# A change to a kernel

A Trainium2 kernel in raw Bass. Each change is traced through the code before it is run; then its result is given, and at the end why.

## The inputs

From the reference program:

~~~python
D_MODEL = 1024
BATCH = 1
SEQ = 256
DEPTH = 2
GRID_W = 64
CTX_LEN = 256
HEAD_DIM = 64
MIX_HEADS = D_MODEL // HEAD_DIM
A_Q_HEADS = MIX_HEADS // 2
A_KV_HEADS = A_Q_HEADS // 4
B_Q_HEADS = MIX_HEADS - A_Q_HEADS
B_KV_HEADS = B_Q_HEADS // 4
WINDOW = 128
BLOCK = 128
NA_ROWS = 8
NA_COLS = 16
NA_QCOLS = 16
NA_KCOLS = NA_QCOLS + NA_COLS
C_HEADS = D_MODEL // (2 * HEAD_DIM)
C_V_DIM = 2 * HEAD_DIM
D_FF = 4 * D_MODEL
ROPE_THETA = 10000.0
EPS = 1e-6
A_QW = A_Q_HEADS * HEAD_DIM
A_KVW = A_KV_HEADS * HEAD_DIM
B_QW = B_Q_HEADS * HEAD_DIM
B_KVW = B_KV_HEADS * HEAD_DIM
EVEN_WIDTHS = (A_QW, A_KVW, A_KVW, B_QW, B_KVW, B_KVW)
EVEN_IN = A_QW + 2 * A_KVW + B_QW + 2 * B_KVW
EVEN_OUT = A_QW + B_QW
C_QKW = C_HEADS * 2 * HEAD_DIM
C_VW = C_HEADS * C_V_DIM
ODD_IN = 2 * C_QKW + C_VW
A_HEADS = 6
A_NOPE = 64
A_ROPE = 32
A_V = 64
Q_LORA = 768
KV_LORA = 256
B_HEADS = 6
DILATED_PATTERNS = ((128, 1), (512, 4), (2048, 16))
C_HEADS_2 = 4
IDX_HEADS = 8
IDX_DIM = 64
def setup_inputs(seed=0):
    out = dict(first_inputs(seed))
    for name, value in second_inputs(seed + 1).items():
        if name != "x":
            out[name + "_2"] = value
    return out
def setup_inputs(seed=0):
    import zlib
    import numpy as np
    out = dict(_drawn_inputs(seed))
    spreads = {}
    factors = {'norm1_g': 5.11,
     'a_sink': 8.0,
     'b_rpb': 8.0,
     'lam_q1': 8.0,
     'lam_k1': 3.142,
     'lam_q2': 3.138,
     'subln_g': 6.192,
     'b_ada_2': 5.642,
     'q_norm_g_2': 8.0,
     'kv_norm_g_2': 8.0}
    for name, (base, spread) in spreads.items():
        noise = np.random.default_rng([zlib.crc32(name.encode()), seed]).standard_normal(out[name].shape)
        drawn = base * np.exp(spread * noise) if base else spread * noise
        out[name] = jnp.asarray(drawn.astype(out[name].dtype))
    for name, factor in factors.items():
        out[name] = (out[name] * factor).astype(out[name].dtype)
    return out
~~~

## The kernel

This version passes the check below. Parts that the changes do not touch are left out, as marked.

~~~python
import math
from contextlib import ExitStack
import concourse.bass as bass
import numpy as np
from concourse import mybir
F32 = mybir.dt.float32
F32R = mybir.dt.float32r
ALU = mybir.AluOpType
ACT = mybir.ActivationFunctionType
AX = mybir.AxisListType
P = 128
D = 1024
# ... lines 13 to 27 left out
C_ID, C_ONE, C_RQ, C_RM = 0, 128, 256, 384
# ... lines 29 to 49 left out
def program(nc, wall, aall, const, prm, xin, rpb, ali, out):
    with ExitStack() as top:
# ... lines 52 to 54 left out
        def sem(name):
            if name not in sems:
                sems[name] = top.enter_context(nc.semaphore(name))
            return sems[name]
        ps = top.enter_context(nc.psum_tensor("ps", [P, 8, 512], F32))
# ... lines 60 to 65 left out
        RS = sb("RS", [P, 512])
        VR = sb("VR", [P, 2, 4])
# ... lines 68 to 75 left out
        ident = cst[:, C_ID:C_ID + P]
        ones = cst[:, C_ONE:C_ONE + P]
        E = wk1[:, :, :].rearrange("p (g r) n -> p g r n", g=2)
        PT = wk2[:, :, :].rearrange("p (g r) n -> p g r n", g=2)
        SQ = wk1
        Y = wk2[:, 0:2, :]
        DG = RS[:, :].rearrange("p (g r n) -> p g r n", g=2, r=2)
        OS = RS[:, 0:N].rearrange("p (g n) -> p g n", g=2)
        DS = RS[:, N:2 * N].rearrange("p (g n) -> p g n", g=2)
# ... lines 85 to 95 left out
        s0 = ExitStack()
        Q0 = sb("Q0", [P, 8, 2 * N], F32, s0)
        K0 = sb("K0", [P, 2, 2, 2 * N], F32, s0)
        V0 = sb("V0", [P, 4, N], F32, s0)
        BI = sb("BI", [P, 2, 8, N], F32, s0)
        s0.close()
# ... lines 102 to 118 left out
        QA = sb("QA", [P, 6, N], F32, b2)
        KA = sb("KA", [P, 6, N], F32, b2)
        VA = sb("VA", [P, 2, 384], F32, b2)
        KK = sb("KK", [P, N], F32, b2)
        KI = sb("KI", [P, 2, N], F32, b2)
        AL = sb("AL", [P, 10, 384], F32, b2)
        MO = sb("MO", [P, 2, P], F32, b2)
        WI = sb("WI", [P, 2, 8], F32, b2)
        IX = sb("IX", [P, 384], F32, b2)
        M8 = sb("M8", [P, 16], F32, b2)
        PQ = sb("PQ", [P, 8, N], F32, b2)
        CQh = sb("CQh", [P, 8, N], F32R, b2)
        CQl = sb("CQl", [P, 8, N], F32R, b2)
        b2.close()
        KOFF, KLEN = (0, P), (P, 2 * P)
        class Norm:
            def __init__(self, src, n, T, width, streams, dst, eps=1e-6, keep=None, ready=None,
                         direct=False):
                self.src, self.n, self.T, self.width, self.eps = src, n, T, width, eps
                self.streams = streams
                self.dst = dst
                self.keep = keep
                self.ready = ready
                self.direct = direct
        def adacol(s, v, t):
            return ada[:, s, v, t:t + 1]
        def xt(k, T):
            return X[:, k, 0:T]
        def mod(scale_row, s, v, t0):
            return lambda k: SC[:, scale_row, k:k + 1], lambda k: adacol(s, v, t0 + k)
        Hd = (lambda k: Hh[:, k, :], lambda k: Hl[:, k, :])
        Hdx = (lambda k: Hh[:, k, 0:N], lambda k: Hl[:, k, 0:N])
        Gd = (lambda k: Gh[:, k, :], lambda k: Gl[:, k, :])
        def counted(name, base):
            return lambda k: [(name, base + k + 1)]
        norms = {}
        norms["l0a"] = Norm(xt, 8, 512, D, [(0, *mod(0, 0, 0, 0)), (N, *mod(1, 0, 1, 0))], Hd, direct=True,
                            ready=lambda k: [("x_landed", 16)])
        norms["l0b"] = Norm(xt, 8, 512, D, [(0, *mod(2, 0, 0, 24)), (N, *mod(3, 0, 1, 24))], Hd,
                            ready=counted("out_added", 0))
        norms["l1a"] = Norm(xt, 8, 512, D, [(0, *mod(4, 1, 0, 0)), (N, *mod(5, 1, 1, 0))], Hd,
                            ready=counted("mlp_added", 25))
        norms["l1b"] = Norm(xt, 8, 256, D, [(0, *mod(6, 1, 0, 24))], Hdx, ready=counted("out_added", 8))
        norms["fin"] = Norm(xt, 8, 256, D, [(0, *mod(8, 2, 2, 0))], Gd, ready=counted("mlp_added", 57),
                            keep=(lambda k: X[:, k, 0:N], lambda k: par[:, P_FIN + k:P_FIN + k + 1], None))
        for l in range(2):
            norms[f"q{l}"] = Norm(lambda k, T: PQ[:, k, 0:T], 6, 256, 768,
                                  [(0, lambda k, l=l: par[:, P_QN + 6 * l + k:P_QN + 6 * l + k + 1], None)],
                                  (lambda k: CQh[:, k, :], lambda k: CQl[:, k, :]),
                                  ready=lambda k: [])
# ... lines 169 to 187 stand in the diff
            def __init__(self, T, rope, dst, rest=()):
                self.T, self.rope = T, rope
                self.dst = dst if isinstance(dst, list) else [(slice(0, dst.shape[0]), dst)]
                self.rest = rest
        class Proj:
            outs = 0
            ropes = 0
            def __init__(self, u0, tiles):
                self.u0, self.tiles = u0, tiles
                self.o0, self.r0 = Proj.outs, Proj.ropes
                Proj.outs += len(tiles)
                Proj.ropes += sum(t.rope is not None for t in tiles)
            def rope_index(self, i):
                return self.r0 + sum(t.rope is not None for t in self.tiles[:i])
        def rows(r):
            return slice(64 * r, 64 * r + 64)
        def halves(ap):
            return [(rows(r), ap(r)[rows(r)]) for r in range(2)]
        def l0_tile(i):
            if i < 4:
                return Tile(512, "q", Q0[:, i, 0:N], [(slice(0, P), Q0[:, i, N:2 * N])])
            if i == 4:
                return Tile(512, "q", halves(lambda r: K0[:, 0, r, 0:N]), halves(lambda r: K0[:, 0, r, N:2 * N]))
            if i < 9:
                return Tile(512, None, Q0[:, i - 1, :])
            return Tile(512, None, halves(lambda r: K0[:, 1, r, :]))
        p_l0 = Proj(U_L0, [l0_tile(i) for i in range(L0_FM)])
        V_L0 = Proj.outs
        Proj.outs += 4
        p_l1 = Proj(U_L1, [Tile(256, "q", halves(lambda r, i=i: Q1[:, i, r, :])) for i in range(8)]
                    + [Tile(512, "q", K1[:, i, 0:N], [(slice(0, P), K1[:, i, N:2 * N])]) for i in range(8)])
        def b2_tile(i):
            if i < 3 or 6 <= i < 8:
                n = i if i < 3 else i - 3
                return Tile(256, None, halves(lambda r: QZ[:, n, r, :]))
            return Tile(256, None, KQ[:, i - 3 if i < 6 else i - 5, :])
        V_L1 = Proj.outs
        Proj.outs += 16
        O_IX = []
        p_a, p_b, V_B2, p_g, p_uq, p_uk, V_UV = [], [], [], [], [], [], []
        for l in range(2):
            u = U_B2 + l * B2_UNITS
            p_a.append(Proj(u, [Tile(256, None, PQ[:, i, :]) for i in range(8)] + [Tile(256, "m", KK[0:96, :])]))
            p_b.append(Proj(u + 9, [b2_tile(i) for i in range(B2_FM2)]))
            V_B2.append(Proj.outs)
            Proj.outs += 2
            O_IX.append(Proj.outs)
            Proj.outs += 8
            Proj.outs += 4
            p_g.append(Proj(u + 29, [Tile(256, None, GT[:, i, :]) for i in range(KT)]))
# ... lines 238 to 246 left out
        def two(ap, n):
            return ap[:, None, :].to_broadcast([P, 2, n])
# ... lines 249 to 311 left out
        for l in range(2):
            norms[f"q{l}"].ready = lambda k, l=l: [("proj_out", p_a[l].o0 + 9), ("rope_out", p_a[l].r0 + 1)]
        @block.sync
        def _(sp):
# ... lines 316 to 361 left out
            sp.wait_ge(sem("modded"), norms["ln1"].t0 + 8)
# ... lines 363 to 365 left out
        def _(act):
# ... lines 367 to 380 left out
            def square(n, k):
                for name, value in n.ready(k):
                    act.wait_ge(sem(name), value)
                t = n.t0 + k
                if t >= 4:
                    act.wait_ge(sem("sq_used"), t - 3)
                act.activation(SQ[:, t % 4, 0:n.T], n.src(k, n.T), ACT.Square).then_inc(sem("sq"), 1)
# ... lines 388 to 390 left out
            def his(n):
                for k in range(n.n):
                    act.wait_ge(sem("modded"), n.t0 + k + 1)
                    for c0, _, shift in n.streams:
                        c1 = min(c0 + N, n.T)
                        o, m = n.dst[0](k)[:, c0:c1], M[:, (n.t0 + k) % 2, c0:c1]
# ... lines 397 to 401 left out
            def evac(pr, i):
                t, o = pr.tiles[i], pr.o0 + i
# ... lines 404 to 468 left out
            def mlp(u0, h0, T, g0, n):
                def quarter(it, last=None):
                    for j in range(16):
# ... lines 472 to 479 left out
                        elif last and j > 8:
                            square(last, j - 9)
                    if last:
                        square(last, 7)
# ... lines 484 to 500 left out
            squares(norms["l0a"])
            for g in range(2):
                ada_rows(g)
            his(norms["l0a"])
# ... lines 505 to 514 left out
            out_proj(U_L0_OUT, norms["l0b"])
            his(norms["l0b"])
            mlp(U_L0_MLP, 0, 512, 4, norms["l1a"])
            his(norms["l1a"])
# ... lines 519 to 527 left out
            out_proj(U_L1_OUT, norms["l1b"])
            his(norms["l1b"])
            mlp(U_L1_MLP, 32, 256, 8, norms["fin"])
            his(norms["fin"])
            for l in range(2):
# ... lines 533 to 543 left out
                squares(norms[f"kv{l}"])
# ... lines 545 to 551 left out
                his(norms[f"kv{l}"])
# ... lines 553 to 555 left out
                for c in range(3):
# ... lines 557 to 560 left out
                    if c == 0:
                        act.wait_ge(sem("nlo"), norms[f"kv{l}"].h0 + 2)
# ... lines 563 to 572 left out
                    act.activation(GT[:, i, :], bank, ACT.Copy, scale=0.5).then_inc(sem("proj_out"), 1)
                act.wait_ge(sem("ix_used"), 4 * (l + 1))
                for i in range(6):
                    ahead(u0 + 37 + i)
                    evac(p_uq[l], i)
                ahead(u0 + 43)
                act.wait_ge(sem("w_used"), u0 + 44)
                for i in range(3):
                    bank = ps[:, (p_uk[l] + i) % 4, 0:N]
                    act.activation(KA[0:64, 2 * i, :], bank[0:64, :], ACT.Copy)
                    act.activation(KA[0:64, 2 * i + 1, :], bank[64:128, :], ACT.Copy).then_inc(sem("proj_out"), 1)
                ahead(u0 + 44)
                evac_v(u0 + 44, V_UV[l], [VA[:, t, :] for t in range(2)])
                act.wait_ge(sem("sb_done"), l + 1)
                attend(*J_B2[l])
                for i in range(KT):
                    ahead(u0 + 45 + i)
                squares(norms[f"ln{l}"])
                if l == 0:
                    his(norms["ln0"])
        @block.vector
        def _(dve):
            linked = [0]
            def link(ins):
                linked[0] += 1
                ins.then_inc(sem("dve_link"), 1)
                dve.wait_ge(sem("dve_link"), linked[0])
            def split_lo(u, slot):
                dve.wait_ge(sem("w_hi"), u + 1)
                dve.tensor_tensor(wlo[:, slot, :], raw[:, slot, :], whi[:, slot, :].bitcast(F32), ALU.subtract)\
                   .then_inc(sem("w_lo"), 1)
            def ahead(u):
                if u + AHEAD < UNITS:
                    split_lo(u + AHEAD, (u + AHEAD) % SLOTS)
            def ada_cols(g, s, gl, vecs):
                dve.wait_ge(sem("ada_tr"), g + 1)
                src = ps[:, 7, 0:ADA_N].rearrange("p (c j r) -> p r j c", c=3, j=4)
                for v in vecs:
                    if isinstance(gl, int):
                        dst = ada[:, s, v, 12 * gl:12 * gl + 12]
                        bias = par[:, P_AB + 48 * s + 12 * gl:P_AB + 48 * s + 12 * gl + 12]
                    else:
                        dst = ada[:, s, v, bass.ds(12 * gl, 12)]
                        bias = par[:, bass.ds(12 * gl + (P_AB + 48 * s), 12)]
                    ins = dve.tensor_tensor(dst.rearrange("p (j c) -> p j c", j=4), src[:, v, :, :],
                                            bias.rearrange("p (j c) -> p j c", j=4), ALU.add)
                ins.then_inc(sem("ada_ready"), 1)
            def scale_row(row, s, v, t0, gain):
                src = ada[:, s, v, t0:t0 + 8]
                if gain is None:
                    link(dve.tensor_scalar(SC[:, row, :], src, 1.0, None, ALU.add))
# ... lines 624 to 643 stand in the diff
                    dve.wait_ge(sem("nhi"), n.h0 + k + 1)
                    m = M[:, (n.t0 + k) % 2, :]
                    for c0, _, shift in n.streams:
                        c1 = min(c0 + N, n.T)
                        h, o = n.dst[0](k)[:, c0:c1].bitcast(F32), n.dst[1](k)[:, c0:c1]
                        if n.keep or shift is None:
                            ins = dve.tensor_tensor(o, m[:, c0:c1], h, ALU.subtract)
                        else:
                            ins = dve.scalar_tensor_tensor(o, m[:, c0:c1], shift(k), h, ALU.add, ALU.subtract)
                    ins.then_inc(sem("nlo"), 1)
                dve.wait_ge(sem("spread"), n.idx + 1)
                for k in range(n.n):
                    t = n.t0 + k
                    if n.dst and n.h0 + k > 1:
                        dve.wait_ge(sem("nlo"), n.h0 + max(k - 1, 0))
                    src = n.src(k, n.T)
                    if n.keep:
                        x, g, b = n.keep[0](k), n.keep[1](k), n.keep[2]
                        ins = dve.scalar_tensor_tensor(x, src, g, root[:, 0:n.T], ALU.mult, ALU.mult)
                        if b is not None:
                            link(ins)
                            ins = dve.tensor_scalar(x, x, b(k), None, ALU.add)
                        if n.streams:
                            link(ins)
                            ins = dve.tensor_scalar(M[:, t % 2, 0:n.T], x, n.streams[0][1](k), n.streams[0][2](k),
                                                    ALU.mult, ALU.add)
                    else:
                        for c0, scale, _ in n.streams:
                            c1 = min(c0 + N, n.T)
                            ins = dve.scalar_tensor_tensor(M[:, t % 2, c0:c1], src[:, c0:c1], scale(k), root[:, c0:c1],
                                                           ALU.mult, ALU.mult)
                    ins.then_inc(sem("modded"), 1)
                    if n.dst and k:
                        lo(k - 1)
                if n.dst:
                    lo(n.n - 1)
            def rope(pr, i):
                t = pr.tiles[i]
                r = pr.rope_index(i)
                n, c, s = (128, C_COS, C_SIN) if t.rope == "q" else (96, C_COSM, C_SINM)
                dve.wait_ge(sem("rope_rot"), r + 1)
                if r >= 2:
                    dve.wait_ge(sem("rope_out"), r - 1)
                link(dve.tensor_tensor(wk1[0:n, 2 + r % 2, 0:N], wk1[0:n, r % 2, 0:N], cst[0:n, c:c + N], ALU.mult))
                link(dve.tensor_tensor(wk1[0:n, r % 2, 0:N], ps[0:n, 4 + r % 2, 0:N], cst[0:n, s:s + N], ALU.mult))
                for p, dst in t.dst:
                    ins = dve.tensor_tensor(dst, wk1[p, 2 + r % 2, 0:N], wk1[p, r % 2, 0:N], ALU.add)
                ins.then_inc(sem("rope_out"), 1)
            def steps(pr, lo, hi):
                for i in range(lo, hi):
                    ahead(pr.u0 + i)
                    if i and pr.tiles[i - 1].rope:
                        rope(pr, i - 1)
                if hi == len(pr.tiles) and pr.tiles[-1].rope:
                    rope(pr, hi - 1)
            def attend(j0, j1):
                for s in range(j0, j1 + (6 if jobs[j0].diff else 5)):
                    if j0 <= s - 6 < j1 and jobs[s - 6].diff:
                        g = s - 6
                        dve.wait_ge(sem("sub_hi"), g - j0 + 1)
                        dve.scalar_tensor_tensor(jobs[g].dst[1], ps[:, 5, 0:P], SC[:, 12, 0:1],
                                                 jobs[g].dst[0].bitcast(F32), ALU.mult, ALU.subtract)\
# ... lines 706 to 714 left out
                    if j0 <= s - 4 < j1 and jobs[s - 4].gate is not None:
# ... lines 716 to 719 left out
                        dve.tensor_tensor(MO[:, g % 2, :], ps[:, 6 + g % 2, 0:P], jobs[g].gate, ALU.mult)\
                           .then_inc(sem("o_m"), 1)
                    if s < j1:
# ... lines 723 to 726 left out
                        if j.bias is not None:
                            nb = j.bias.shape[2]
                            w = ps[:, b0:b0 + 2, 0:nb]
                            if j.pre == 1.0:
                                link(dve.tensor_tensor(w, w, j.bias, ALU.add))
                            else:
                                link(dve.scalar_tensor_tensor(w, w, j.pre, j.bias, ALU.mult, ALU.add))
                        link(dve.tensor_reduce(st[:, 0:2], ps[:, b0:b0 + 2, 0:j.nk], AX.X, ALU.max))
                        if j.sink is None:
                            dve.tensor_scalar(st[:, 2:4], st[:, 0:2], -j.post, None, ALU.mult)\
                               .then_inc(sem("m_done"), 1)
                        else:
                            link(dve.scalar_tensor_tensor(st[:, 2:4], st[:, 0:2], -j.post,
                                                          nsink[:, j.sink:j.sink + 2], ALU.mult, ALU.min))
                            dve.tensor_tensor(st[:, 8:10], st[:, 2:4], nsink[:, j.sink:j.sink + 2], ALU.subtract)\
                               .then_inc(sem("m_done"), 1)
                    if j0 <= s - 1 < j1:
# ... lines 744 to 747 left out
                        if j.sink is not None:
                            link(dve.tensor_tensor(st[:, 4:6], st[:, 4:6], st[:, 8:10], ALU.add))
                        link(dve.reciprocal(st[:, 6:8], st[:, 4:6]))
                        if j.diff:
                            link(dve.scalar_tensor_tensor(st[:, 10:11], st[:, 4:5], st[:, 7:8], lam[:, 4:5],
                                                          ALU.mult, ALU.mult))
                            e0, e1 = E[:, g % 2, 0, 0:j.nk], E[:, g % 2, 1, 0:j.nk]
                            ins = dve.scalar_tensor_tensor(e0, e1, st[:, 10:11], e0, ALU.mult, ALU.add)
                        else:
                            if g - 2 >= j0:
                                dve.wait_ge(sem("t_done"), g - 1)
                            for r in range(2):
                                ins = dve.tensor_scalar(DG[:, g % 2, r, :], ident, st[:, 6 + r:7 + r], None, ALU.mult)
# ... lines 761 to 767 left out
            def index_heads(l, p):
                if p == 0:
                    dve.wait_ge(sem("proj_out"), O_IX[l])
                    link(dve.tensor_scalar(WI[:, :, :], V2[:, :, P:P + 8], 8 ** -0.5, None, ALU.mult))
                for h in (2 * p, 2 * p + 1):
                    dve.wait_ge(sem("proj_out"), O_IX[l] + h + 1)
                    for t in range(2):
                        sl = slice(KOFF[t], KOFF[t] + KLEN[t])
                        base = IX[:, sl] if h else cst[:, C_CAU + KOFF[t]:C_CAU + KOFF[t] + KLEN[t]]
                        ins = dve.scalar_tensor_tensor(IX[:, sl], RI(h)[:, sl], WI[:, t, h:h + 1], base,
                                                       ALU.mult, ALU.add)
                    if h % 2 == 0:
                        link(ins)
                ins.then_inc(sem("ix_used"), 1)
                dve.wait_ge(sem("ix_used"), 4 * l + p + 1)
            def topk_round(l, p):
# ... lines 784 to 786 left out
                link(ins)
                for t in range(2):
                    ins = dve.match_replace(ws[t], M8[:, 8 * t:8 * t + 8], ws[t], TAKEN)
                link(ins)
                if p == TOPK // 8 - 1:
                    dve.tensor_scalar(SEL, IX[:, :], -2.0e38, NEG, ALU.is_gt, ALU.mult).then_inc(sem("sel_done"), 1)
            def add_out(u0, o0, add):
                for i in range(KT):
                    ahead(u0 + i)
                    dve.wait_ge(sem("w_used"), u0 + i + 1)
                    add(i, ps[:, i % 4, :]).then_inc(sem("out_added"), 1)
            def gated(s, t0, T):
                def add(i, bank):
                    for v in range(T // N):
                        x = X[:, i, N * v:N * v + N]
                        ins = dve.scalar_tensor_tensor(x, bank[:, N * v:N * v + N], adacol(s, v, t0 + i), x,
                                                       ALU.mult, ALU.add)
                    return ins
                return add
            def mlp(u0, h0, T, s, g0, s_next, vecs):
                with dve.Fori(0, QUARTERS) as it:
                    def lo(j):
                        dve.wait_ge(sem("hid_h"), 8 * it + (h0 + j + 1))
                        dve.tensor_tensor(HIDl[:, j, 0:T], M[:, j % 2, 0:T], HIDh[:, j, 0:T].bitcast(F32),
                                          ALU.subtract).then_inc(sem("hid"), 1)
                    for j in range(16):
                        v = u0 + j + AHEAD
                        split_lo(16 * it + v, v % SLOTS)
                        if j < 8:
                            dve.wait_ge(sem("hid_r"), 8 * it + (h0 + j + 1))
                            dve.wait_ge(sem("hid"), 8 * it + (h0 + j + 1))
                            dve.tensor_tensor(M[:, j % 2, 0:T], Y[:, j % 2, 0:T], Y[:, j % 2, 0:T], ALU.mult)\
                               .then_inc(sem("hid_a"), 1)
                            dve.wait_ge(sem("hid_a"), 8 * it + (h0 + j + 1))
                            lo(j)
                        else:
                            i = j - 8
                            dve.wait_ge(sem("w_used"), 16 * it + (u0 + j + 1))
                            gated(s, 40, T)(i, ps[:, 2 + i % 2, :]).then_inc(sem("mlp_added"), 1)
                    ada_cols(1 * it + g0, s_next, it, vecs)
            dve.memset(scs[:, :, :], 0.0).then_inc(sem("dve_link"), 1)
            linked[0] += 1
            dve.memset(mhalf[:, :], -0.5).then_inc(sem("mhalf_set"), 1)
            dve.memset(lam[:, 5:6], 0.0).then_inc(sem("hid"), 1)
            dve.memset(lam[:, 6:7], 0.0).then_inc(sem("hid"), 1)
            dve.memset(lam[:, 7:8], 0.0).then_inc(sem("mlp_added"), 1)
            dve.wait_ge(sem("silu_e"), 1)
            link(dve.tensor_scalar(stp[:, 1, :, :], stp[:, 0, :, :], 1.0, None, ALU.add))
            link(dve.reciprocal(stp[:, 0, :, :], stp[:, 1, :, :]))
            dve.tensor_tensor(scs[:, :, 0:3], par[:, P_CV:P_CV + 24].rearrange("p (k v) -> p k v", v=3),
                              stp[:, 0, :, :], ALU.mult).then_inc(sem("scs_ready"), 1)
            link(dve.tensor_scalar(nsink[:, :], par[:, P_SINK:P_SINK + 8], -1.0, None, ALU.mult))
            dve.tensor_tensor(lam[:, 0:2], par[:, P_LAM:P_LAM + 2], par[:, P_LAM + 2:P_LAM + 4], ALU.mult)\
               .then_inc(sem("lam_prod"), 1)
            link(dve.tensor_scalar(SC[:, 12, 0:1], par[:, P_SUB:P_SUB + 1], 1.0 - LAM_INIT, None, ALU.mult))
            for u in range(AHEAD):
                split_lo(u, u)
            dve.wait_ge(sem("lam_e"), 1)
# ... lines 845 to 851 stand in the diff
            scale_row(0, 0, 0, 8, P_N1)
            scale_row(1, 0, 1, 8, P_N1)
            modulate(norms["l0a"])
            steps(p_l0, 0, 8)
            ada_cols(2, 0, 2, (0, 1))
            steps(p_l0, 8, L0_FM)
            for h in range(2):
                ahead(U_L0 + L0_FM + h)
            ada_cols(3, 0, 3, (0, 1))
            dve.wait_ge(sem("rpb_done"), 1)
            attend(*J_L0)
            dve.wait_ge(sem("ada_ready"), 4)
            add_out(U_L0_OUT, 0, gated(0, 16, 512))
# ... lines 865 to 871 stand in the diff
            scale_row(4, 1, 0, 8, P_N1 + 8)
# ... lines 873 to 879 stand in the diff
                ahead(U_L1 + L1_FM + v)
# ... lines 881 to 887 stand in the diff
            scale_row(8, 2, 2, 8, None)
            scale_row(9, 2, 2, 32, None)
# ... lines 890 to 908 stand in the diff
                for v in range(6):
                    ahead(u0 + 23 + v)
                    if v >= 2:
                        index_heads(l, v - 2)
                for i in range(KT):
                    ahead(u0 + 29 + i)
                    dve.wait_ge(sem("proj_out"), p_g[l].o0 + i + 1)
                    dve.scalar_tensor_tensor(GT[:, i, :], PQ[:, i, :], 1.0, GT[:, i, :], ALU.add, ALU.mult)
                    topk_round(l, i)
                steps(p_uq[l], 0, 6)
                ahead(u0 + 43)
                ahead(u0 + 44)
                if l == 0:
                    dve.wait_ge(sem("ali_landed"), 16)
                dve.wait_ge(sem("sb_done"), l + 1)
                attend(*J_B2[l])
                def add(i, bank, l=l):
                    x = X[:, i, 0:N]
                    link(dve.tensor_scalar(x, x, ALPHA, None, ALU.mult))
                    return dve.scalar_tensor_tensor(x, bank[:, 0:N], SC[:, 10 + l, i:i + 1], x, ALU.mult, ALU.add)
                add_out(u0 + 45, 16 + 8 * l, add)
                dve.wait_ge(sem("mean_sum"), l + 1)
                link(dve.tensor_scalar(RS[:, 0:N], ps[:, 7, 0:N], 1.0 / D, None, ALU.mult))
                for k in range(KT):
# ... lines 933 to 939 stand in the diff
            def root(dst, src, T):
                return pool.tensor_tensor(dst, src, mhalf[:, 0:1].to_broadcast([P, T]), ALU.pow)
# ... lines 942 to 949 stand in the diff
                        pool.tensor_tensor(acc, prev, SQ[:, t % 4, 0:n.T], ALU.add)\
                            .then_inc(sem("sq_used"), 2 if k == 1 else 1)
                        pool.wait_ge(sem("sq_used"), t + 1)
                pool.wait_ge(sem("var"), n.idx + 1)
                root(VR[:, 1, 0:n.T // P], VR[:, 0, 0:n.T // P], n.T // P).then_inc(sem("rstd"), 1)
            def sub_roots(j0, j1):
                for g in range(j0, j1):
                    st = small[:, g % 4, :]
                    pool.wait_ge(sem("sub_sq"), g - j0 + 1)
                    pool.tensor_scalar(st[:, 12:13], st[:, 11:12], 1.0 / P, 1e-6, ALU.mult, ALU.add)\
                        .then_inc(sem("sub_var"), 1)
                    pool.wait_ge(sem("sub_var"), g - j0 + 1)
                    root(st[:, 13:14], st[:, 12:13], 1).then_inc(sem("sub_rs"), 1)
                    pool.wait_ge(sem("sub_rs"), g - j0 + 1)
                    pool.tensor_scalar(DS[:, g % 2, :], ident, st[:, 13:14], None, ALU.mult)\
                        .then_inc(sem("sub_diag"), 1)
            def zeros(pairs, name):
                for ap in pairs:
                    for r in range(2):
                        ins = pool.memset(ap(r)[rows(1 - r)], 0.0)
                ins.then_inc(sem(name), 1)
            zeros([lambda r: K0[:, :, r, :]], "l0_zeros")
            pool.wait_ge(sem("l0_zeros"), 1)
            pool.wait_ge(sem("mhalf_set"), 1)
            roots(norms["l0a"])
            pool.wait_ge(sem("rpb_landed"), 16 * 4)
            pool.wait_ge(sem("cst_landed"), 16)
            for t in range(2):
                pool.tensor_scalar(BI[:, t, :, :], BI[:, t, :, :], 8.0, None, ALU.mult).then_inc(sem("rpb_x8"), 1)
            pool.wait_ge(sem("rpb_x8"), 2)
            for t in range(2):
                ins = pool.tensor_tensor(BI[:, t, :, :], BI[:, t, :, :],
                                         cst[:, None, C_NBR + N * t:C_NBR + N * t + N].to_broadcast([P, 8, N]), ALU.add)
            ins.then_inc(sem("rpb_done"), 1)
            roots(norms["l0b"])
            roots(norms["l1a"])
            pool.wait_ge(sem("nlo"), norms["l1a"].h0 + 8)
            zeros([lambda r: Q1[:, :, r, :]], "l1_zeros")
            pool.wait_ge(sem("l1_zeros"), 1)
            sub_roots(*J_L1)
            roots(norms["l1b"])
            roots(norms["fin"])
            pool.wait_ge(sem("nlo"), norms["fin"].h0 + 8)
            zeros([lambda r: QZ[:, :, r, :], lambda r: KI[:, r, :]], "b2_zeros")
            pool.wait_ge(sem("b2_zeros"), 1)
            for l in range(2):
                pool.wait_ge(sem("rope_out"), p_a[l].r0 + 1)
                pool.tensor_copy(KA[64:96, :, :], KK[64:96, None, :].to_broadcast([32, 6, N])).then_inc(sem("kr_done"), 1)
                pool.wait_ge(sem("kr_done"), l + 1)
                roots(norms[f"q{l}"])
                roots(norms[f"kv{l}"])
                pool.wait_ge(sem("sel_done"), l + 1)
                pool.wait_ge(sem("ali_landed"), 16 * (l + 1))
                pool.tensor_tensor(AL[:, 6:10, :], AL[:, 6:10, :], SEL[:, None, :].to_broadcast([P, 4, 384]), ALU.add)\
                    .then_inc(sem("sb_done"), 1)
                for k in range(1, KT):
                    pool.wait_ge(sem("out_added"), 16 + 8 * l + k + 1)
                    prev = RS[:, 0:N] if k > 1 else X[:, 0, 0:N]
                    pool.tensor_tensor(RS[:, 0:N], prev, X[:, k, 0:N], ALU.add).then_inc(sem("tile_summed"), 1)
                    pool.wait_ge(sem("tile_summed"), 7 * l + k)
                roots(norms[f"ln{l}"])
        @block.tensor
        def _(pe):
            def mm3(o, a, b, first, last):
                pe.matmul(o, a[0], b[0], start=first, stop=False)
                pe.matmul(o, a[0], b[1], start=False, stop=False)
                return pe.matmul(o, a[1], b[0], start=False, stop=last)
            def wtile(slot, c0, n):
                return whi[:, slot, c0:c0 + n], wlo[:, slot, c0:c0 + n]
            def ada_mm(a, kt, slot, lap, g):
                pe.wait_ge(sem(f"a_landed{slot}"), 16 * lap)
                if kt == 0 and (not isinstance(g, int) or g):
                    pe.wait_ge(sem("ar_ready"), g)
                for j in range(4):
                    ins = pe.matmul(ps[32 * j:32 * j + 32, 6, 0:ADA_N], scs[:, kt, :],
                                    aring[:, slot, ADA_N * j:ADA_N * j + ADA_N], start=(kt == 0), stop=(kt == KT - 1))
                ins.then_inc(sem("a_used"), 1)
            def ada_turn(g):
                pe.wait_ge(sem("ar_ready"), g + 1)
                if not isinstance(g, int) or g:
                    pe.wait_ge(sem("ada_ready"), g)
                for c in range(3):
                    ins = pe.transpose(ps[:, 7, P * c:P * c + P], AR[:, P * c:P * c + P], ident)
                ins.then_inc(sem("ada_tr"), 1)
# ... lines 1034 to 1051 stand in the diff
                    return
                r = pr.rope_index(i)
                n, c = (128, C_RQ) if t.rope == "q" else (96, C_RM)
                pe.wait_ge(sem("proj_out"), pr.o0 + i + 1)
                if r >= 2:
                    pe.wait_ge(sem("rope_out"), r - 1)
                pe.matmul(ps[0:n, 4 + r % 2, 0:N], cst[0:n, c:c + n], wk1[0:n, r % 2, 0:N], start=True, stop=True)\
                  .then_inc(sem("rope_rot"), 1)
            def rots(pr, i):
                for n in {3: (0, 1), 4: (2, 3)}.get(i, (i - 1,) if i > 4 else ()):
                    rot(pr, n)
            def project(pr, lo, hi, x, kts=KT, ready=None, after=None):
                groups = [range(i, i + 1) for i in range(lo, hi)]
                if ready is not None:
                    groups = [range(0, TOGETHER)] + groups[TOGETHER:]
                for group in groups:
                    for i in group:
                        pe.wait_ge(sem("w_lo"), pr.u0 + i + 1)
                        if pr.o0 + i >= 4:
                            pe.wait_ge(sem("proj_out"), pr.o0 + i - 3)
                    for k in range(kts):
                        if group[0] == 0 and ready is not None:
                            pe.wait_ge(sem("nlo"), ready + k + 1)
                        for i in group:
                            T = pr.tiles[i].T
                            ins = mm3(ps[:, (pr.o0 + i) % 4, 0:T], wtile((pr.u0 + i) % SLOTS, P * k, P),
                                      (x[0](k)[:, 0:T], x[1](k)[:, 0:T]), k == 0, k == kts - 1)
                            if k == kts - 1:
                                ins.then_inc(sem("w_used"), 1)
                    for i in group:
                        rots(pr, i)
                        if after:
                            after(i)
                if hi == len(pr.tiles):
                    rot(pr, hi - 1)
            def values(u, o0, toks, x, after=None):
                for half in range(2):
                    pe.wait_ge(sem("w_lo"), u + half + 1)
                    for t in range(toks):
                        o = o0 + t
                        if half == 0:
                            pe.wait_ge(sem("proj_out"), o - 3)
                        for k in range(4):
                            kk = 4 * half + k
                            ins = mm3(ps[:, o % 4, 0:N],
                                      (x[0](kk)[:, P * t:P * t + P], x[1](kk)[:, P * t:P * t + P]),
                                      wtile((u + half) % SLOTS, N * k, N), kk == 0, kk == KT - 1)
                    ins.then_inc(sem("w_used"), 1)
                    if after:
                        after(half)
            def attend(j0, j1):
                for s in range(j0, j1 + (5 if jobs[j0].diff else 3)):
# ... lines 1104 to 1110 left out
                    if j0 <= s - 2 < j1:
# ... lines 1112 to 1118 left out
                        for r in range(1 if j.diff else 2):
                            for kt in range(j.nk // P):
                                o, e = ps[:, 4 + r, P * kt:P * kt + P], E[:, g % 2, r, P * kt:P * kt + P]
                                if j.diff:
                                    ins = pe.transpose(o, e, ident)
# ... lines 1124 to 1168 left out
            def mlp(u0, h0, T, ready, a0, g0):
                with pe.Fori(0, QUARTERS) as it:
                    for group in [range(0, TOGETHER)] + [range(j, j + 1) for j in range(TOGETHER, 16)]:
# ... lines 1172 to 1180 left out
                        for k in range(KT):
                            if group[0] == 0:
                                pe.wait_ge(sem("nlo"), ready + k + 1)
# ... lines 1184 to 1204 left out
            pe.matmul(ps[:, 5, 0:2], ones, lam[:, 0:2], start=True, stop=True).then_inc(sem("lam_sum"), 1)
            sums(norms["l0a"])
# ... lines 1207 to 1213 left out
            spread(norms["l0a"])
# ... lines 1215 to 1219 left out
            project(p_l0, 0, L0_FM, Hx, ready=norms["l0a"].h0, after=ada_between)
# ... lines 1221 to 1229 left out
            sums(norms["l0b"])
            spread(norms["l0b"])
            mlp(U_L0_MLP, 0, 512, norms["l0b"].h0, 4 * KT, 4)
            pe.wait_ge(sem("ada_ready"), 8)
            sums(norms["l1a"])
            spread(norms["l1a"])
            project(p_l1, 0, L1_FM, Hx, ready=norms["l1a"].h0)
# ... lines 1237 to 1244 left out
            sums(norms["l1b"])
            spread(norms["l1b"])
            mlp(U_L1_MLP, 32, 256, norms["l1b"].h0, 8 * KT, 8)
            pe.wait_ge(sem("ada_ready"), 12)
            sums(norms["fin"])
            spread(norms["fin"])
            for l in range(2):
                u0 = U_B2 + l * B2_UNITS
                project(p_a[l], 0, B2_FM1, Gx, ready=norms["fin" if l == 0 else "ln0"].h0)
# ... lines 1254 to 1256 left out
                spread(norms[f"q{l}"])
                project(p_b[l], 4, 5, Gx)
                sums(norms[f"kv{l}"])
                project(p_b[l], 5, 7, Gx)
                spread(norms[f"kv{l}"])
# ... lines 1262 to 1275 left out
                pe.wait_ge(sem("nlo"), norms[f"kv{l}"].h0 + 2)
# ... lines 1277 to 1301 left out
                pe.matmul(ps[:, 7, 0:N], ones, RS[:, 0:N], start=True, stop=True).then_inc(sem("mean_sum"), 1)
                sums(norms[f"ln{l}"])
                spread(norms[f"ln{l}"])
# ... lines 1305 to 1426 left out
~~~

## The check

Each version is built for the chip and then run in the instruction-level simulator with its race detector on. The run must end, and the outputs must be finite and agree with the reference within bounds. A version can fail by a data race, a semaphore race, a deadlock, NaN or inf, wrong values, a read of memory that it has not written, or a refusal by the build. The simulator fills memory that was never written with NaN and refuses most reads of bytes that still belong to an earlier tile.

## Change 1, to the kernel above

~~~diff
--- before.py
+++ after.py
@@ -169,19 +169,17 @@
             norms[f"kv{l}"] = Norm(lambda k, T: PQ[:, 6 + k, 0:T], 2, 256, 256,
                                    [(0, lambda k, l=l: par[:, P_KVN + 2 * l + k:P_KVN + 2 * l + k + 1], None)],
                                    (lambda k: CQh[:, 6 + k, :], lambda k: CQl[:, 6 + k, :]),
-                                   ready=lambda k: [])
+                                   ready=lambda k: [], direct=True)
             norms[f"ln{l}"] = Norm(xt, 8, 256, D, [(0, *mod(9, 2, 2, 24))] if l == 0 else [],
                                    Gd if l == 0 else None, eps=1e-5, ready=counted("centred", 8 * l), direct=True,
                                    keep=(lambda k: X[:, k, 0:N],
                                          lambda k, l=l: par[:, P_LNG + 8 * l + k:P_LNG + 8 * l + k + 1],
                                          lambda k, l=l: par[:, P_LNB + 8 * l + k:P_LNB + 8 * l + k + 1]))
         order = ["l0a", "l0b", "l1a", "l1b", "fin", "q0", "kv0", "ln0", "q1", "kv1", "ln1"]
-        tiles = split_tiles = added = 0
+        tiles = split_tiles = 0
         for idx, name in enumerate(order):
             n = norms[name]
             n.t0, n.h0, n.idx = tiles, split_tiles, idx
-            n.s0 = added
-            added += not n.direct
             tiles += n.n
             split_tiles += n.n if n.dst else 0
         class Tile:
@@ -624,20 +622,10 @@
                 else:
                     link(dve.scalar_tensor_tensor(SC[:, row, :], src, 1.0, par[:, gain:gain + 8], ALU.add, ALU.mult))
             def variance(n):
-                if n.direct:
-                    dve.wait_ge(sem("sq_used"), n.t0 + n.n)
-                else:
-                    dve.wait_ge(sem("ss"), n.s0 + 1)
-                for t in range(n.T // P):
-                    link(dve.tensor_tensor_reduce(RS[:, P * t:P * t + P], ps[:, 7, P * t:P * t + P], ident, 1.0, 0.0,
-                                                  ALU.mult, ALU.add, VR[:, 0, t:t + 1]))
-                dve.tensor_scalar(VR[:, 0, 0:n.T // P], VR[:, 0, 0:n.T // P], 1.0 / n.width, n.eps, ALU.mult, ALU.add)\
+                dve.wait_ge(sem("sq_used"), n.t0 + n.n)
+                tt = n.T // P
+                dve.tensor_scalar(VR[:, 0, 0:tt], ps[:, 7, 0:2 * tt:2], 1.0 / n.width, n.eps, ALU.mult, ALU.add)\
                    .then_inc(sem("var"), 1)
-            def diagonals(n):
-                dve.wait_ge(sem("rstd"), n.idx + 1)
-                for t in range(n.T // P):
-                    ins = dve.tensor_scalar(RS[:, P * t:P * t + P], ident, VR[:, 1, t:t + 1], None, ALU.mult)
-                ins.then_inc(sem("diag"), 1)
             def modulate(n):
                 root = ps[:, 7, :]
                 def lo(k):
@@ -845,7 +833,6 @@
             link(dve.tensor_tensor(lam[:, 4:5], lam[:, 3:4], lam[:, 2:3], ALU.subtract))
             link(dve.tensor_scalar(lam[:, 4:5], lam[:, 4:5], -LAM_INIT, None, ALU.add))
             variance(norms["l0a"])
-            diagonals(norms["l0a"])
             for g in range(2):
                 ada_cols(g, 0, g, (0, 1))
             dve.wait_ge(sem("ada_ready"), 2)
@@ -865,7 +852,6 @@
             scale_row(2, 0, 0, 32, P_N2)
             scale_row(3, 0, 1, 32, P_N2)
             variance(norms["l0b"])
-            diagonals(norms["l0b"])
             modulate(norms["l0b"])
             mlp(U_L0_MLP, 0, 512, 0, 4, 1, (0, 1))
             dve.wait_ge(sem("ada_ready"), 8)
@@ -873,7 +859,6 @@
             scale_row(5, 1, 1, 8, P_N1 + 8)
             scale_row(6, 1, 0, 32, P_N2 + 8)
             variance(norms["l1a"])
-            diagonals(norms["l1a"])
             modulate(norms["l1a"])
             steps(p_l1, 0, L1_FM)
             for v in range(8):
@@ -881,7 +866,6 @@
             attend(*J_L1)
             add_out(U_L1_OUT, 8, gated(1, 16, 256))
             variance(norms["l1b"])
-            diagonals(norms["l1b"])
             modulate(norms["l1b"])
             mlp(U_L1_MLP, 32, 256, 1, 8, 2, (2,))
             dve.wait_ge(sem("ada_ready"), 12)
@@ -890,19 +874,16 @@
             scale_row(10, 2, 2, 16, None)
             scale_row(11, 2, 2, 40, None)
             variance(norms["fin"])
-            diagonals(norms["fin"])
             modulate(norms["fin"])
             for l in range(2):
                 u0 = U_B2 + l * B2_UNITS
                 steps(p_a[l], 0, B2_FM1)
                 steps(p_b[l], 0, 2)
                 variance(norms[f"q{l}"])
-                diagonals(norms[f"q{l}"])
                 steps(p_b[l], 2, 4)
                 modulate(norms[f"q{l}"])
                 steps(p_b[l], 4, 5)
                 variance(norms[f"kv{l}"])
-                diagonals(norms[f"kv{l}"])
                 steps(p_b[l], 5, 7)
                 modulate(norms[f"kv{l}"])
                 steps(p_b[l], 7, B2_FM2)
@@ -933,7 +914,6 @@
                     dve.tensor_tensor(X[:, k, 0:N], X[:, k, 0:N], RS[:, 0:N], ALU.subtract)\
                        .then_inc(sem("centred"), 1)
                 variance(norms[f"ln{l}"])
-                diagonals(norms[f"ln{l}"])
                 modulate(norms[f"ln{l}"])
         @block.gpsimd
         def _(pool):
@@ -942,8 +922,8 @@
             def roots(n):
                 if not n.direct:
                     acc = RS[:, 0:n.T]
-                    pool.wait_ge(sem("spread"), n.idx)
-                    for k in range(1, n.n):
+                    pool.wait_ge(sem("sq_used"), n.t0)
+                    for k in range(1, n.n - 1):
                         t = n.t0 + k
                         pool.wait_ge(sem("sq"), t + 1)
                         prev = acc if k > 1 else SQ[:, n.t0 % 4, 0:n.T]
@@ -1034,18 +1014,26 @@
             def sums(n):
                 if n.idx:
                     pe.wait_ge(sem("modded"), n.t0)
-                if not n.direct:
-                    pe.wait_ge(sem("sq_used"), n.t0 + n.n)
-                    pe.matmul(ps[:, 7, 0:n.T], ones, RS[:, 0:n.T], start=True, stop=True).then_inc(sem("ss"), 1)
-                    return
-                for k in range(n.n):
-                    t = n.t0 + k
-                    pe.wait_ge(sem("sq"), t + 1)
-                    pe.matmul(ps[:, 7, 0:n.T], ones, SQ[:, t % 4, 0:n.T], start=(k == 0), stop=(k == n.n - 1))\
-                      .then_inc(sem("sq_used"), 1)
+                def part(sq, first, last):
+                    for t in range(n.T // P):
+                        ins = pe.matmul(ps[:, 7, 2 * t:2 * t + 2], sq[:, P * t:P * t + P], ones[:, 0:2],
+                                        start=first and t == 0, stop=last and t == n.T // P - 1)
+                    return ins
+                if n.direct:
+                    for k in range(n.n):
+                        pe.wait_ge(sem("sq"), n.t0 + k + 1)
+                        part(SQ[:, (n.t0 + k) % 4, :], k == 0, k == n.n - 1).then_inc(sem("sq_used"), 1)
+                else:
+                    pe.wait_ge(sem("sq_used"), n.t0 + n.n - 1)
+                    part(RS, True, False)
+                    pe.wait_ge(sem("sq"), n.t0 + n.n)
+                    part(SQ[:, (n.t0 + n.n - 1) % 4, :], False, True).then_inc(sem("sq_used"), 1)
             def spread(n):
-                pe.wait_ge(sem("diag"), n.idx + 1)
-                pe.matmul(ps[:, 7, 0:n.T], ones, RS[:, 0:n.T], start=True, stop=True).then_inc(sem("spread"), 1)
+                pe.wait_ge(sem("rstd"), n.idx + 1)
+                for t in range(n.T // P):
+                    ins = pe.matmul(ps[:, 7, P * t:P * t + P], VR[:, 1, t:t + 1].to_broadcast([P, P]), ident,
+                                    start=True, stop=True)
+                ins.then_inc(sem("spread"), 1)
             def rot(pr, i):
                 t = pr.tiles[i]
                 if t.rope is None:
~~~

### Trace

**Step 1, the hunks in order.**
- Norm table: `kv0` and `kv1` become `direct=True`; the counter behind `n.s0` goes.
- `variance`: drops `ss` and the identity reduces through `RS`. It becomes one `tensor_scalar` from `ps[:, 7, 0:2*tt:2]` to `VR[:, 0, 0:tt]`. `diagonals` and `diag` go, with every printed call.
- `roots`: the wait becomes `sq_used >= n.t0` instead of `spread >= n.idx`; the loop is `range(1, n.n - 1)`.
- `sums`: squares become the stationary operand and `ones[:, 0:2]` the moving one, into bank 7 columns 0 to 2tt-1. Non-direct norms add `RS` plus the last square on PE.
- `spread`: waits `rstd`, and multiplies a broadcast `VR[:, 1, t:t+1]` by `ident` into bank 7.

**Step 2, the algebra.** A matmul gives lhsT.T @ rhs. In `part`, out[m, c] = sum over k of sq[k, P*t+m] * 1, so token m of tile t has its sum on partition m in columns 2t and 2t+1. `ps[:, 7, 0:2 * tt:2]` takes columns 0, 2, 4, 6 for T=512 and 0, 2 for T=256. In `spread`, out[m, n] = sum over k of VR[k] * I[k, n] = VR[n], on every partition m. That is the layout `root[:, c0:c1]` reads. Each `VR` value is written on 128 partitions by `root(VR[:, 1, 0:n.T // P], ...)`, so no unwritten column enters a zero product.

**Step 3, are the starts right with four outputs in one bank?** For `l0a`, k=0: t=0 has start, t=1, 2, 3 do not. The Trainium skill's PSUM page says `first_mm` clears the bits of the whole bank for the quadrants written, and a later matmul overwrites where the bit is clear. So columns 2 to 7 are overwritten at k=0, and all eight accumulate at k=1..7. The columns are disjoint, which is the idiom that page allows. For a non-direct norm, `part(RS, True, False)` starts and the last square accumulates. The stop flag reaches only the last tile, but on hardware that flag has no observable effect. In `spread` each tile starts afresh; clearing leaves data alone and nothing accumulates afterwards.

**Step 4, the count of `sq_used`.** Tile bases: l0a 0, l0b 8, l1a 16, l1b 24, fin 32, q0 40, kv0 46, ln0 48, q1 56, kv1 62, ln1 64. For l0b, Pool runs k=1..6: k=1 adds 2 (8 to 10), k=3 reaches 12, k=6 reaches 15. PE waits `n.t0 + n.n - 1` = 15 and `sq` 16, then adds 1 for 16. DVE waits 16. For q0, k=1..4 gives 42, 43, 44, 45; PE brings 46. kv0 is direct: PE adds 47 and 48, and `variance` waits 48. ln0 then ends at 56, and q1's Pool waits 56. Every total agrees.

**Step 5, can Pool and PE increments mix?** PE's last increment follows its wait for all Pool increments of that norm. Pool's next increments follow `pool.wait_ge(sem("sq_used"), n.t0)`, which needs every earlier PE increment. For kv, Pool takes only the `var` path. One writer is active at a time, so each value has one source.

**Step 6, slot reuse in `SQ`.** ACT waits `sq_used >= t - 3` before writing slot t % 4. Square 47 (slot 3) waits 44, and 44 follows Pool's use of square 43. Square 49 (slot 1) waits 46, which is PE's increment after reading 45 in slot 1. The square PE now reads last is therefore held. For kv, PE needs `sq` 47 and 48; ACT needs only 43 and 44 for those, supplied by q0's Pool loop. No cycle arises, and `sums(kv)` already depended on these squares at this place.

**Step 7, is `RS` safe with the weaker wait?** Formerly `spread` read `RS`; now it reads only `VR` and `ident`. The remaining norm reader is `part(RS, ...)`, ahead of the increment that brings `sq_used` to the end of that norm. MATMULs complete in program order, per the Trainium skill's TensorE page. So `sq_used >= 16` before l1a's first Pool write covers l0b's read. Attention's `DG`, `OS` and `DS` share `RS`: Pool's first l1b add also waits `sq`, and those squares wait `out_added`, which DVE gives after its attention and after `w_used` of the output projection on PE. Conversely, DVE writes attention data after `modulate`, behind `spread`, behind the `RS` matmuls. For q1, `sq_used >= 56` follows ln0's squares, which wait `centred`, so the mean in `RS` has been read.

**Step 8, bank 7 between engines.** `sums` keeps `pe.wait_ge(sem("modded"), n.t0)`, so the previous `root` read is finished. DVE reads the sums after the full `sq_used`. PE overwrites them in `spread` after `rstd`, which Pool gives after `var`, which DVE gives on completion of that read. `modulate` waits `spread`, incremented on the last tile's matmul. The chain is closed without `diag`. Around l0a, `ada_turn` uses bank 7 too; lines 1207 to 1213 are left out, so their guards cannot be checked, including whether any names `diag`. The old `diag` came before DVE's `ada_cols` calls, as `var` does, so removing it loses no printed ordering against those reads.

**Step 9, `VR` reuse.** DVE rewrites `VR[:, 0]` only after the previous `modulate` waited `spread`, hence after Pool read it. Pool rewrites `VR[:, 1]` after the new `var`, behind `sq_used` increments PE made after the previous `spread`. Both are ordered.

**Step 10, operands.** `VR[:, 1, t:t + 1].to_broadcast([P, P])` is a stationary operand with a zero column step on dim 1; dim 0 steps partitions normally. The Trainium skill states no ban on it; its step range for fast weight load includes zero, and fp32 does not use that load. The output [128, 2] starts at a 4-byte boundary inside one bank. The DVE read has one PSUM input, and its output is fp32 in SBUF. `part(RS, ...)` slices a two-dimensional tensor, the other calls a two-dimensional view.

**Step 11, removed waits.** No printed line waits `ss` or `diag` or uses `n.s0`. `variance` loses its linked reduces, and its single instruction depends on no unlinked DVE write. The added PE work stands where the old work stood.

**Step 12, weighing.** No fault follows from the printed lines. The riskiest new access is PE's read of `RS` and the last `SQ` slot, closed by the `sq_used` and `sq` waits in `sums`. The broadcast weights and the omitted ada lines carry the residual doubt. The forecast is a pass.

Verdict before the run: it passes the check (chance of passing: 84 in 100).

### Result

The version passed the check.

## Why change 1 passed

A near version deadlocked:

~~~text
DeadlockException: Deadlock detected!
simulate(): machine quiescent with 26 timeline(s) still parked — deadlock:
  Core 0: PL waits for DVE, DVE waits for PL.
  The program has branches, so an instruction said to be still to come may never run.
  Core 0: PL is stuck at I-6805 (TensorTensor, kernel.py:921): var (Sem156) is 6 and must be >= 7. DVE I-5248 (TensorScalarPtr, kernel.py:627) would add 1, but DVE is stuck at it; 4 
~~~

From that version to this one:

~~~diff
--- before.py
+++ after.py
@@ -170,5 +170,5 @@
                                    [(0, lambda k, l=l: par[:, P_KVN + 2 * l + k:P_KVN + 2 * l + k + 1], None)],
                                    (lambda k: CQh[:, 6 + k, :], lambda k: CQl[:, 6 + k, :]),
-                                   ready=lambda k: [])
+                                   ready=lambda k: [], direct=True)
             norms[f"ln{l}"] = Norm(xt, 8, 256, D, [(0, *mod(9, 2, 2, 24))] if l == 0 else [],
                                    Gd if l == 0 else None, eps=1e-5, ready=counted("centred", 8 * l), direct=True,
~~~

The place most easily broken is a two-tile norm on the non-direct path. `for k in range(1, n.n - 1):` is empty for `n.n` = 2, so Pool never forms `RS` and never adds to `sq_used`; PE still waits for `sq_used` at `n.t0 + n.n - 1`. For `kv0` (t0 = 46) that is 47, while `q0` ends at 46. PE's own last increment stands behind that wait.

The version that passes sets `direct=True` on the `kv` norms. After its `modded` wait, PE then waits only for `sq` 47 and 48, and `part(...)` brings `sq_used` to 47 and 48. DVE's `variance` wait for 48 is met, and Pool goes straight to its wait for `var`.

The near version lacks only that flag. Its message shows Pool needing `var` >= 7, the `kv0` value (idx 6), with DVE stuck at the `variance` instruction that would add it. The text breaks off before naming DVE's semaphore; the wait printed directly before that instruction in `variance` is `sq_used` >= 48, and by the counts above `sq_used` stands at 46, with PE parked in `sums` too. The deciding rule comes from the code: a counted wait needs an increment that can come before it.

The trace in hindsight. The forecast was right. Step 4 decided it: "kv0 is direct: PE adds 47 and 48", with `variance` waiting for 48, and step 6 showed that the squares wait only for 43 and 44. Recounted, the bases, the `l0b` run 10 to 15 and the `q0` run 42 to 45 all hold. The trace did not say what the shortened loop does to a two-tile norm without the flag; the near run supplies that. Step 8 left the ada lines around `l0a` open, because they are left out; the pass settles that doubt for the simulator, as it does the broadcast weights of step 10. Neither is settled for a chip: not run.

To carry over. When a counted loop is shortened by moving its last trip to another engine, run it for the smallest norm that takes that path: an empty loop leaves both its result and its increments missing.
